# A change to a kernel

A Trainium2 kernel in Tile for eight cores. Each change is traced through the code before it is run; then its result is given, and at the end why.

## The inputs

From the reference program:

~~~python
D_MODEL = 1024
BATCH = 1
SEQ = 256
DEPTH = 2
N_BRANCH = 4
BRANCH_WIDTH = 256
SGU_HEADS = 4
SGU_HEAD_DIM = BRANCH_WIDTH // SGU_HEADS
SGU_CHUNK = 128
CONV_WIDTH = 3
POOL_WINDOWS = (2, 4, 8, 16)
POOL_GROUPS = len(POOL_WINDOWS)
POOL_GROUP_DIM = BRANCH_WIDTH // POOL_GROUPS
GLA_HEADS = 4
GLA_DK = 32
GLA_DV = BRANCH_WIDTH // GLA_HEADS
GLA_RANK = 16
GLA_TAU = 16.0
GLA_CHUNK = 64
D_FF = 2816
N_EXPERTS = 8
TOP_K = 2
EPS = 1e-6
A_COLS = 2 * BRANCH_WIDTH
B_COLS = 3 * BRANCH_WIDTH
C_COLS = BRANCH_WIDTH
D_COLS = 2 * GLA_HEADS * GLA_DK + 2 * GLA_HEADS * GLA_DV + GLA_RANK
G_COLS = N_BRANCH * D_MODEL
IN_COLS = A_COLS + B_COLS + C_COLS + D_COLS + G_COLS
SPLITS = (A_COLS, A_COLS + B_COLS, A_COLS + B_COLS + C_COLS, A_COLS + B_COLS + C_COLS + D_COLS)
N_DENSE = (DEPTH + 1) // 2
N_MOE = DEPTH // 2
kernel_name = "hybrid_gated_multimixer_moe_trunk"
~~~

The reference program's inputs, by name, type and shape, before any split over the cores:

~~~text
x: bfloat16 [1, 256, 1024]
norm_mix: bfloat16 [2, 1024]
w_in: bfloat16 [2, 1024, 6416]
b_gate: bfloat16 [2, 4, 1024]
sgu_w: bfloat16 [2, 4, 128, 128]
sgu_b: bfloat16 [2, 4, 128]
sgu_norm: bfloat16 [2, 256]
conv_w: bfloat16 [2, 3, 256]
conv_b: bfloat16 [2, 256]
pool_w: bfloat16 [2, 4, 64, 64]
pool_scale: bfloat16 [2, 256]
gla_wg2: bfloat16 [2, 16, 128]
gla_bg: bfloat16 [2, 128]
gla_norm: bfloat16 [2, 64]
branch_proj: bfloat16 [2, 4, 256, 1024]
w_out: bfloat16 [2, 1024, 1024]
norm_ffn: bfloat16 [2, 1024]
ffn_w1: bfloat16 [1, 1024, 2816]
ffn_w3: bfloat16 [1, 1024, 2816]
ffn_w2: bfloat16 [1, 2816, 1024]
moe_router: bfloat16 [1, 1024, 8]
moe_w1: bfloat16 [1, 8, 1024, 2816]
moe_w3: bfloat16 [1, 8, 1024, 2816]
moe_w2: bfloat16 [1, 8, 2816, 1024]
final_norm: bfloat16 [1024]
~~~

## The kernel

This version passes the check below. Parts that the changes do not touch are left out, as marked.

~~~python
import ml_dtypes
import numpy as np
import concourse.bass as bass
from concourse import mybir
BF = mybir.dt.bfloat16
HF = mybir.dt.float16
F32 = mybir.dt.float32
ACT = mybir.ActivationFunctionType
OP = mybir.AluOpType
AX = mybir.AxisListType
GROUPS = [list(range(8))]
EPS = 1e-6
SH = ("core_a", "core_b", "hbm")
S, D, F = 256, 1024, 2816
FL = F // 8
CAP = 128
A0, B0, C0, D0, G0 = 0, 512, 1280, 1536, 2320
ET = mybir.EngineType
I32 = mybir.dt.int32
def input_shard_spec():
    return {
        "norm_ffn": (None, SH),
# ... lines 23 to 37 left out
def _tables():
    p = np.arange(128)[:, None]
    f = np.arange(128)[None, :]
    ident = (p == f).astype(np.float32)
    ones = np.ones((128, 128), np.float32)
    upper = (p <= f).astype(np.float32)
    iota = np.broadcast_to(np.arange(256)[None, :], (128, 256))
    rep = (p % 32 == f % 32).astype(np.float32)
    const = np.concatenate([ident, ones, upper, iota, rep], axis=1)
    band = np.zeros((8, 128, 2, 256), np.float32)
    for r in range(8):
# ... lines 49 to 56 left out
def kernel(tc, ins, outs):
    nc = tc.nc
    with tc.manual_schedule(engines={ET.SP, ET.PE, ET.Activation, ET.DVE, ET.Pool}):
        _kernel(tc, nc, ins, outs[0])
def _kernel(tc, nc, ins, out):
# ... lines 62 to 65 left out
    def dep(a, b, sync=False):
        cls = mybir.DependencyClass.Sync if sync else mybir.DependencyClass.NoSync
        tc.add_manual_dep(a.ins, b.ins.name, mybir.DependencyInfo(cls, mybir.DependencyReason.DATA), reason="order")
    def flip(q):
        return q + 1 - (q % 2) * 2
    import contextlib
    with contextlib.ExitStack() as st:
        cpool = st.enter_context(tc.sbuf_pool(name="cpool", bufs=1))
        wpool = st.enter_context(tc.sbuf_pool(name="wpool", bufs=1))
        apool = st.enter_context(tc.sbuf_pool(name="apool", bufs=1))
        tpool = st.enter_context(tc.sbuf_pool(name="tpool", bufs=1))
        tf = st.enter_context(tc.sbuf_pool(name="tf", bufs=12))
        tb = st.enter_context(tc.sbuf_pool(name="tb", bufs=7))
        psum = st.enter_context(tc.psum_pool(name="psum", bufs=8))
        def ps(name, dtype=F32):
            return psum.tile([128, 512 if dtype == F32 else 1024], dtype, name=name, tag="ps")
        def tft(name):
            return tf.tile([128, S], F32, name=name, tag="tf")
        stream = []
        LEAD = 1.8
        def wdma(out_, in_, us, gate=True):
            d = sp.dma_start(out=out_, in_=in_)
            if gate:
                t, j = 0.0, len(stream) - 1
                while j >= 0 and t < LEAD:
                    t += stream[j][1]
                    j -= 1
                if j >= 0:
                    dep(d, stream[j][0], sync=True)
            stream.append((d, us))
            return d
        def load_branch_w(l):
            w = ins["w_in"][l].rearrange("(k p) n -> p k n", p=128)
            wb = wpool.tile([128, 8, 448], BF, name=f"wb{l}", tag="wb")
            pool_e.memset(wb[:, :, 144:160], 0.0)
            def ld(a, z, src, n=None):
                wdma(wb[:, :, a:z], w[:, :, src if n is None else bass.ds(src, n)], 0.73 if z - a > 32 else 0.45, l > 0)
            h, own, oth = pid_s // 2, pid_s * 32, flip(pid_s) * 32
            ld(128, 144, slice(D0 + 768, D0 + 784))
# ... lines 105 to 117 left out
        def load_gate_w(l):
            w = ins["w_in"][l].rearrange("(k p) n -> p k n", p=128)
            wg = wpool.tile([128, 4, 8, 128], BF, name=f"wg{l}", tag="wg")
            for i in range(4):
                for j in range(2):
                    load_small(1)
                    wdma(
                        wg[:, i, 4 * j : 4 * j + 4], w[:, 4 * j : 4 * j + 4, bass.ds(pid_s * 128 + (G0 + i * D), 128)], 0.73
                    )
            return wg
        def load_proj_w(l):
            wp = wpool.tile([128, 8, 128], BF, name=f"wp{l}", tag="wp")
            for i in range(4):
                wdma(wp[32 * i : 32 * i + 32], ins["branch_proj"][l, i].rearrange("(r c) n -> c r n", c=32), 0.36)
            return wp
        def load_out_w(l):
            t = wpool.tile([128, 8, 128], BF, name=f"wo{l}", tag="wo")
            v_ = ins["w_out"][l].rearrange("(k p) n -> p k n", p=128)
            return t, [(t[:, 4 * j : 4 * j + 4], v_[:, 4 * j : 4 * j + 4], 0.73) for j in range(2)]
        x_tok = apool.tile([128, 2, D], BF, name="x_tok", tag="big1")
        const = cpool.tile([128, const_np.shape[1]], HF, name="const")
# ... lines 139 to 142 left out
        pid_g = pool_e.partition_id()
        ident = const[:, 0:128]
        ones = const[:, 128:256]
        upper = const[:, 256:384]
# ... lines 147 to 149 left out
        mh = cpool.tile([128, 2], F32, name="mh")
        dve.memset(mh[:], -0.5)
        warm = cpool.tile([128, 1], F32, name="warm")
        dve.memset(warm[:], 0.0)
        zer = cpool.tile([128, S], F32, name="zer")
        dve.memset(zer[:], 0.0)
        rown = cpool.tile([8, 128], BF, name="rown")
        act.dma_start(out=rown[:], in_=ins["norm_mix"][0].rearrange("(k p) -> k p", p=128))
        rowa = cpool.tile([10, 128], BF, name="rowa")
        rowb = cpool.tile([12, 128], BF, name="rowb")
        rowc = cpool.tile([5, 128], BF, name="rowc")
        wb, wg, wp, wo = [None, None], [None, None], [None, None], [None, None]
        wg2 = cpool.tile([16, 2, 32], BF, name="wg2")
        band = cpool.tile([128, 2, 256], HF, name="band")
        sgw = cpool.tile([128, 2, 128], BF, name="sgw")
        sgb = cpool.tile([1, 2, 128], BF, name="sgb")
        sgn = cpool.tile([128, 2, 32], BF, name="sgn")
        pw = cpool.tile([64, 2, 32], BF, name="pw")
        rt = cpool.tile([128, 8], BF, name="rt")
        oh8 = cpool.tile([128, 8], HF, name="oh8")
        x_own = apool.tile([128, 2, 128], BF, name="x_own")
        wg2r = cpool.tile([16, 2, 4, 32], BF, name="wg2r")
        cx = cpool.tile([128, S + 2], HF, name="cx")
        cs = cpool.tile([128, 2], F32, name="cs")
        halfc = cpool.tile([128, 2, 32], BF, name="halfc")
        ident32 = cpool.tile([128, 128], F32, name="ident32")
        ones32 = cpool.tile([128, 128], F32, name="ones32")
# ... lines 177 to 191 left out
        wb[0] = load_branch_w(0)
        pool_e.tensor_copy(ident32[:], ident)
        pool_e.tensor_copy(wg2r[:], wg2[:].unsqueeze(2).broadcast_to([16, 2, 4, 32]))
        with nc.allow_non_contiguous_dma(reason="small parameter loads"):
# ... lines 196 to 211 left out
        def load_small(n):
            with nc.allow_non_contiguous_dma(reason="small parameter loads"):
                for _ in range(min(n, len(small))):
                    o_, i_ = small.pop(0)
                    sp.dma_start(out=o_, in_=i_)
        sp.dma_start(out=x_own[:], in_=ins["x"][0][:, bass.ds(pid_s * 128, 128)].rearrange("(n p) d -> p n d", p=128))
        wg[0] = load_gate_w(0)
        load_small(100)
        wp[0] = load_proj_w(0)
        zdum = zer[:].bitcast(HF)
        def keep_warm(n):
            p = ps("pdum")
            for _ in range(n):
                pe.matmul(p[:, 0:512], zdum[:, 0:128], zdum[:, 0:512], start=True, stop=True)
        act.activation(warm[:], warm[:], ACT.Softplus)
        keep_warm(8)
        identb = cpool.tile([128, 128], BF, name="identb")
        dve.tensor_copy(identb[:], ident)
        pta = ps("pta", BF)
        pe.transpose(pta[:, 0:8], rown[:], identb[0:8, 0:8])
        g0f = cpool.tile([128, 8], F32, name="g0f")
        dve.tensor_copy(g0f[:], pta[:, 0:8])
        ss0 = cpool.tile([128, 2], F32, name="ss0")
        junk = apool.tile([128, D], BF, name="junk", tag="junk")
        act.activation(junk[:], x_tok[:, 0], ACT.Square, accum_out=ss0[:, 0:1])
        act.activation(junk[:], x_tok[:, 1], ACT.Square, accum_out=ss0[:, 1:2])
        hT = apool.tile([128, 8, S], HF, name="hT0", tag="xa")
        pts = [ps(f"pt{kk}", BF) for kk in range(2)]
# ... lines 240 to 243 left out
        for k in range(8):
            a = (k % 4) * 256
            if k >= 6:
                act.activation(hT[:, k], pts[k // 4][:, a : a + 256], ACT.Copy, scale=g0f[:, k : k + 1])
            else:
                dve.tensor_scalar(hT[:, k], pts[k // 4][:, a : a + 256], g0f[:, k : k + 1], None, OP.mult)
        def make_r(name, ss):
            r = tpool.tile([128, 6], F32, name=f"r_{name}", tag="r4")
            dve.tensor_scalar(r[:, 0:2], ss, 1.0 / D, EPS, OP.mult, OP.add)
            pool_e.tensor_tensor(r[:, 0:2], r[:, 0:2], mh[:], OP.pow)
            dve.tensor_scalar(r[:, 4:6], ss, EPS / D, EPS * EPS, OP.mult, OP.add)
            dg = None
            if name != "f0":
                dg = tft(f"dg_{name}")
                dve.tensor_scalar(dg[:, 0:128], ident32[:], r[:, 0:1], None, OP.mult)
                act.activation(dg[:, 128:256], ident32[:], ACT.Copy, scale=r[:, 1:2])
            dve.tensor_tensor(r[:, 2:4], r[:, 0:2], r[:, 0:2], OP.mult)
            return r, dg
        def make_prb(name, dg):
            p = ps(f"prb_{name}")
            pe.matmul(p[:, 0:S], ones32[:], dg[:], start=True, stop=True)
            return p
        def make_rb(name, p):
            rb = tpool.tile([128, S], F32, name=f"rb_{name}", tag="rb")
            act.copy(rb[:], p[:, 0:S])
            return rb
        class Group:
            def __init__(self, *outs):
                self.outs = outs
                self.block = tc.collective(replica_groups=GROUPS, shared_outs=[o[:] for o in outs], sems=len(outs))
                self.cc = self.block.__enter__()
            def send(self, i, src, pat):
                if pat.startswith("all"):
                    return self.cc.remote_dma_broadcast_einops(
                        self.outs[i][:].rearrange("p r f -> p (r f)"),
                        src[:].rearrange("p r f -> p (r f)"),
                        remote_sem=self.cc.sems[i],
                        rearrange="R p (S f) -> S p (R f)",
                    )
                return self.cc.remote_dma_broadcast_einops(self.outs[i][:], src, remote_sem=self.cc.sems[i], repeat=pat)
            def wait(self, i, inc):
                self.cc.wait_inc(self.cc.sems[i], inc, acquire=[self.outs[i][:]])
                return self.outs[i]
            def allgather(self, i, src):
                return self.wait(i, self.send(i, src, "R p f -> S p R f"))
            def alltoall(self, i, src):
                return self.wait(i, self.send(i, src, "all"))
            def close(self):
                self.block.__exit__(None, None, None)
        def dest(name, tag, f=S, dtype=HF):
            return apool.tile([128, 8, f], dtype, name=name, tag=tag)
        def dest_s(name, w_=1):
            return apool.tile([128, 8, 2, w_], F32, name=f"ssa_{name}", tag=f"ssa{w_}")
        spin = cpool.tile([128, 1], F32, name="spin")
        def norm_exchange(name, gcol, grp, base, route=False, sums_first=False, warmers=8):
            xg = tb.tile([128, S], HF, name=f"xg_{name}", tag="tb")
            dve.tensor_scalar(xg[:], xres[:], pf[:, gcol : gcol + 1], None, OP.mult)
            sq = tb.tile([128, S], BF, name=f"sq_{name}", tag="tb")
            act.activation(sq[:], xres[:], ACT.Square)
            w_ = 9 if route else 1
            p1 = ps(f"pss_{name}")
            p1v = p1[:, 0 : 2 * w_].rearrange("p (n e) -> p n e", n=2)
            if route:
                ptt = ps("pxt", HF)
                for n in range(2):
                    pe.matmul(p1v[:, n, 1:9], xg[:, n * 128 : n * 128 + 128], rt[:], start=True, stop=True)
                for n in range(2):
                    pe.transpose(ptt[:, n * 128 : n * 128 + 128], xg[:, n * 128 : n * 128 + 128], ident)
                xg = tpool.tile([128, 2, 128], HF, name="xtk")
                dve.tensor_copy(xg[:], ptt[:, 0:256].rearrange("p (n f) -> p n f", n=2))
            for n in range(2):
                pe.matmul(p1v[:, n, 0:1], sq[:, n * 128 : n * 128 + 128], ones[:, 0:1], start=True, stop=True)
            keep_warm(warmers)
            ss1 = tpool.tile([128, 2, w_], F32, name=f"ss1_{name}", tag="ss1")
            sums = dve.tensor_copy(ss1[:], p1v)
            pat = "R p n f -> S p n R f" if route else "R p f -> S p R f"
            def send_x():
                return grp.send(base, xg[:], pat)
            def send_s():
                return grp.send(base + 1, ss1[:], "R p n f -> S p R n f")
            if route or sums_first:
# ... lines 325 to 328 left out
                xa = grp.wait(base, i0)
            else:
                i0 = send_x()
                i1 = send_s()
# ... lines 333 to 336 left out
            ss = tpool.tile([128, 2, w_], F32, name=f"ss_{name}", tag="ss")
# ... lines 338 to 341 left out
        scT = cpool.tile([128, 2, S], HF, name="scT")
        sgwT, cdiag = [None, None], [None, None]
        C_G2, C_GG = 2.0 * 0.7978845608028654 * 0.044715, 1.0 / 0.044715
        def prep_bias():
            ptb = ps("ptb", BF)
            pe.transpose(ptb[:, 0:10], rowa[:], identb[0:10, 0:10])
            hbs = cpool.tile([128, 10], F32, name="hbs")
            dve.tensor_scalar(hbs[:, 0:2], ptb[:, 0:2], -1.0, None, OP.mult)
            dve.tensor_scalar(hbs[:, 2:10], ptb[:, 2:10], 0.5, None, OP.mult)
            return hbs
        pf = cpool.tile([128, 17], F32, name="pf")
        def prep_branch():
# ... lines 354 to 358 left out
            cd = cpool.tile([128, 6, 32], BF, name="cdiag")
            dve.tensor_tensor(
                cd[32:64],
                ident[32:64, 32:64].unsqueeze(1).broadcast_to([32, 6, 32]),
                pf[32:64, 2:8].unsqueeze(2).broadcast_to([32, 6, 32]),
                OP.mult,
            )
            t = cpool.tile([128, 2, 128], BF, name="sgwT")
# ... lines 367 to 375 left out
        def prep_gains():
            ptb = ps("ptd", BF)
            pe.transpose(ptb[:, 0:5], rowc[:], identb[0:5, 0:5])
            dve.tensor_copy(pf[:, 12:17], ptb[:, 0:5])
        hbs = xres = None
        def mixer(l, hT, r, dg, grp):
            nonlocal hbs, xres
            b, g = wb[l], wg[l]
            def tgroup(name, lhs, m):
                p = ps(name)
                for k in range(8):
                    pe.matmul(p[0:m, 0:S], lhs(k), hT[:, k], start=(k == 0), stop=(k == 7))
                return p
            y = apool.tile([128, S], HF, name=f"y{l}", tag="y")
            sg = apool.tile([128, 4, S], HF, name=f"sg{l}", tag="sg")
# ... lines 391 to 397 left out
            kq = tb.tile([128, S], HF, name=f"kq{l}", tag="tb")
            if l:
                rb = make_rb(f"m{l}", prb)
            act.copy(kq[64:128], p4[64:128, 0:S])
            if not l:
                rb = make_rb(f"m{l}", prb)
            glr = tpool.tile([16, S], HF, name=f"glr{l}", tag="glr")
# ... lines 405 to 408 left out
            for j in range(2):
                a = 64 + 32 * j
                pkq.append(ps(f"pkq{l}_{j}"))
                pe.matmul(pkq[j][:, 0:S], rep4[a : a + 32], kq[a : a + 32], start=True, stop=True, tile_position=(a, 0))
            pk, pq = pkq
            pv = ps(f"pv{l}")
            pvv = pv[:, 0:384].rearrange("p (n c) -> p n c", n=2)
            def pv_mm(n):
                for k in range(8):
                    pe.matmul(
                        pvv[:, n], hT[:, k, n * 128 : n * 128 + 128], b[:, k, 256:448], start=(k == 0), stop=(k == 7)
                    )
            pv_mm(0)
            pg = ps(f"pg{l}")
            pe.matmul(pg[:, 0:S], wg2r[:, l].rearrange("p a c -> p (a c)"), glr[:], start=True, stop=True)
            spl = tft(f"spl{l}")
            act.activation(spl[:], pg[:, 0:S], ACT.Softplus, scale=-1.0, bias=hbs[:, l : l + 1])
            act.activation(warm[:], warm[:], ACT.Tanh)
            pv_mm(1)
# ... lines 428 to 433 left out
            e1 = tft(f"e1{l}")
            act.activation(e1[:], cum[:], ACT.Exp, scale=1.0 / 16, bias=cs[:, 0:1])
            e2 = tft(f"e2{l}")
            act.activation(e2[:], cum[:], ACT.Exp, scale=-1.0 / 16, bias=cs[:, 1:2])
            vz = tpool.tile([128, 2, 128], HF, name=f"vz{l}", tag="vz")
            for n in range(2):
                dve.tensor_scalar(vz[:, n], pvv[:, n, 0:128], r[:, n : n + 1], None, OP.mult)
            v = vz[:, :, 0:64]
            vq = tpool.tile([128, 2, 64], F32, name=f"vq{l}", tag="vq")
# ... lines 443 to 447 left out
            gv = tpool.tile([128, 2, 64], HF, name=f"gv{l}", tag="gv")
            for n in range(2):
                act.activation(gv[:, n], pvv[:, n, 128:192], ACT.Copy, scale=r[:, 2 + n : 3 + n])
            if l == 0:
                pool_e.tensor_tensor(sgn[:], sgn[:], halfc[:], OP.mult)
            dve.scalar_tensor_tensor(vq[:], vq[:], C_GG, v, OP.add, OP.mult)
            act.activation(vq[:], vq[:], ACT.Tanh, scale=C_G2 / 2)
            if l == 0:
                prep_branch()
# ... lines 457 to 459 left out
            v2 = tpool.tile([128, 2, 64], F32, name=f"v2{l}", tag="v2")
            dve.scalar_tensor_tensor(v2[:], vq[:], 1.0, v, OP.add, OP.mult)
            nv = tpool.tile([128, 2], F32, name=f"nv{l}", tag="nv")
            nrm = tpool.tile([128, 2], F32, name=f"nrm{l}", tag="nrm")
            jk = tpool.tile([128, 64], F32, name=f"jk{l}", tag="jk")
            uq = tft(f"uq{l}")
            def gate_mm(i):
                return tgroup(f"pgate{l}_{i}", lambda k: g[:, i, k], 128)
            def gate_part(i, p, ks):
                for k in ks:
                    pe.matmul(p[:, 0:S], g[:, i, k], hT[:, k], start=(k == 0), stop=(k == 7))
            def gate_ev(i, p):
                gs = tft(f"gs{l}_{i}")
                dve.tensor_tensor(gs[:], p[:, 0:S], rb[:], OP.mult)
                c = 2 + 4 * l + i
                act.activation(sg[:, i], gs[:], ACT.Tanh, scale=0.5, bias=hbs[:, c : c + 1])
            pg0 = gate_mm(0)
            pcs = []
            for n in range(4):
                pc = ps(f"pc{l}_{n}")
                pcs.append(pc)
                for s_ in range(n // 2 + 1):
                    m_ = 64 if n % 2 == 0 and s_ == n // 2 else 128
                    pe.matmul(
                        pc[0:m_, s_ * 64 : s_ * 64 + 64],
                        khat[32 * n : 32 * n + 32, s_ * 128 : s_ * 128 + m_],
                        qdec[32 * n : 32 * n + 32, 64 * n : 64 * n + 64],
                        start=True,
                        stop=True,
                        tile_position=(32 * n, 0),
                    )
            dve.tensor_tensor(scT[0:64, 0, 0:64], pcs[0][0:64, 0:64], upper[0:64, 0:64], OP.mult)
            dve.tensor_tensor(scT[:, 0, 64:128], pcs[1][:, 0:64], upper[:, 64:128], OP.mult)
            act.copy(scT[:, 0, 128:192], pcs[2][:, 0:64])
            for n in range(2):
                act.activation(jk[:], v2[:, n], ACT.Square, accum_out=nv[:, n : n + 1])
# ... lines 496 to 502 left out
            th = tft(f"th{l}")
            act.activation(th[:], p1s[:], ACT.Tanh, scale=0.5)
            pg1 = ps(f"pgate{l}_1")
            gate_part(1, pg1, range(4))
            pm = ps(f"pm{l}")
            for n in range(2):
                pe.matmul(pm[0:32, n * 128 : n * 128 + 128], ones[0:1, 0:32], sgb[:, l], start=(n == 0), stop=False)
            po = ps(f"po{l}")
            pe.matmul(po[:, 0:64], scT[:, 0, 0:128], gv[:, 0], start=True, stop=True)
            pe.matmul(po[:, 64:128], scT[:, 0, 128:256], gv[:, 0], start=True, stop=False)
            pe.matmul(po[:, 64:128], scT[:, 1, 128:256], gv[:, 1], start=False, stop=True)
            for n in range(2):
                act.activation(jk[:], po[:, n * 64 : n * 64 + 64], ACT.Square, accum_out=nrm[:, n : n + 1])
            dve.scalar_tensor_tensor(uq[0:32], uq[0:32], C_GG, p1s[0:32], OP.add, OP.mult)
            dve.scalar_tensor_tensor(nrm[:], nrm[:], 1.0 / 64, r[:, 4:6], OP.mult, OP.add)
            pool_e.tensor_tensor(nrm[:], nrm[:], mh[:], OP.pow)
            act.activation(th[0:32], uq[0:32], ACT.Tanh, scale=C_G2 / 2)
            pcv = ps(f"pcv{l}")
            for i in range(3):
# ... lines 522 to 528 left out
            pl = tpool.tile([64, S], HF, name=f"pl{l}", tag="pl")
            act.copy(pl[:], pp[0:64, 0:S])
            vn = tpool.tile([128, 2, 32], HF, name=f"vn{l}", tag="vn")
            for n in range(2):
                dve.scalar_tensor_tensor(vn[:, n], v2[:, n, 0:32], nv[:, n : n + 1], sgn[:, l], OP.mult, OP.mult)
            dve.scalar_tensor_tensor(y[32:64], pcv[32:64, 0:S], pf[32:64, l : l + 1], p1s[64:96], OP.add, OP.mult)
            for n in range(2):
                pe.matmul(pm[0:32, n * 128 : n * 128 + 128], vn[:, n], sgwT[l], start=False, stop=(n == 1))
            ur = tft(f"ur{l}")
            dve.scalar_tensor_tensor(ur[:], th[:], 1.0, p1s[:], OP.add, OP.mult)
            on = tpool.tile([128, 2, 32], HF, name=f"on{l}", tag="on")
            for n in range(2):
                act.activation(on[:, n], po[:, n * 64 : n * 64 + 32], ACT.Copy, scale=nrm[:, n : n + 1])
            gate_part(1, pg1, range(6, 7))
            pp2 = ps(f"pp2{l}")
            pe.matmul(pp2[64:96, 0:S], pw[:, l], pl[:], start=True, stop=True, tile_position=(0, 64))
            gate_part(1, pg1, range(7, 8))
            pg2 = ps(f"pgate{l}_2")
            gate_part(2, pg2, range(2))
            po2 = ps(f"po2{l}")
            for n in range(2):
                pe.matmul(po2[96:128, n * 128 : n * 128 + 128], on[:, n], ident, start=True, stop=True, tile_position=(0, 96))
            act.activation(y[64:96], pp2[64:96, 0:S], ACT.Copy, scale=pf[64:96, 8 + l : 9 + l])
            dve.tensor_scalar(ur[96:128], ur[96:128], pf[96:128, 10 + l : 11 + l], 0.5, OP.mult, OP.mult)
            dve.scalar_tensor_tensor(y[0:32], pm[0:32, 0:S], UFAC, ur[0:32], OP.mult, OP.mult)
# ... lines 554 to 575 left out
            mm = [tb.tile([128, S], HF, name=f"m{l}_{i}", tag="tb") for i in range(4)]
            for i in range(2, 4):
                act.copy(mm[i][:], pj[i][:, 0:S])
            for i in range(2):
                dve.scalar_tensor_tensor(mm[i][:], sg[:, i], 1.0, pj[i][:, 0:S], OP.add, OP.mult)
# ... lines 581 to 584 left out
            mg = tb.tile([128, S], HF, name=f"mg{l}", tag="tb")
# ... lines 586 to 588 left out
            if l == 0:
                xres = apool.tile([128, S], F32, name="xres")
                pt = ps("ptx", BF)
                for n in range(2):
                    pe.transpose(pt[:, n * 128 : n * 128 + 128], x_own[:, n], identb[:])
                act.copy(xres[:], pt[:, 0:256])
                prep_gains()
            keep_warm(8)
            pd = ps("pdum")
            for _ in range(10):
                pe.matmul(pd[:, 0:S], zdum[:, 0:128], mg[:], start=True, stop=True)
            ma = grp.allgather(1, mg[:])
            pw_ = ps(f"pwo{l}")
            for rr in range(8):
                pe.matmul(pw_[:, 0:S], wo[l][:, rr], ma[:, rr], start=(rr == 0), stop=(rr == 7))
            dve.scalar_tensor_tensor(xres[:], pw_[:, 0:S], 0.5, xres[:], OP.mult, OP.add)
        UFAC = 0.5
        w1 = wpool.tile([128, 8, FL], BF, name="w1", tag="fw1")
        w3 = wpool.tile([128, 8, FL], BF, name="w3", tag="fw3")
# ... lines 608 to 614 left out
        w2r = wpool.tile([128, 3, D], BF, name="w2r", tag="fw2")
# ... lines 616 to 618 left out
        def fload(n):
            for _ in range(min(n, len(fq))):
                wdma(*fq.pop(0))
        mw1 = wpool.tile([128, 8, F], BF, name="mw1")
        mw3 = wpool.tile([128, 8, F], BF, name="mw3")
# ... lines 624 to 634 left out
        def mload(n, after=None):
            for _ in range(min(n, len(mlist))):
                d = wdma(*mlist.pop(0))
                if after is not None:
                    dep(d, after, sync=True)
                    after = None
        r0, dg0 = make_r("x", ss0[:])
# ... lines 642 to 652 left out
        wb[1] = load_branch_w(1)
        grp = Group(dest("ya0", "ya"), dest("ma0", "ma"), dest("xa_f0", "big1"), dest_s("f0"))
        mixer(0, hT, r0, dg0, grp)
        xa, _, r, dg = norm_exchange("f0", 14, grp, 2, warmers=5)
        grp = Group(dest("fin", "ya"), dest("xa_m1", "xa"), dest_s("m1"))
        rh = tpool.tile([128, 4], F32, name="rh")
        dve.tensor_scalar(rh[:], r[:, 0:4], 0.5, None, OP.mult)
        def ffn_mm(n, w):
            p = ps("pff")
            for k in range(8):
                pe.matmul(p[:, 0:FL], xa[:, k, n * 128 : n * 128 + 128], w[:, k], start=(k == 0), stop=(k == 7))
            return p
        fth = apool.tile([128, 2, FL], F32, name="fth", tag="ma")
        fav = apool.tile([128, 2, FL], HF, name="fav", tag="junk")
        favt = apool.tile([128, 2, 3, 128], HF, name="favt", tag="sg")
        def ffn_u(n, pa):
            th = fth[:, n]
            act.activation(th, pa[:, 0:FL], ACT.Tanh, scale=rh[:, n : n + 1])
            dve.scalar_tensor_tensor(th, th, 1.0, pa[:, 0:FL], OP.add, OP.mult)
            return th
        def ffn_v(n, u, pb_):
            av = fav[:, n]
            dve.scalar_tensor_tensor(av, u, rh[:, 2 + n : 3 + n], pb_[:, 0:FL], OP.mult, OP.mult)
            return av
        def ffn_t(n, av):
            p = ps(f"pav{n}", HF)
            for i, m in pieces:
                pe.transpose(p[0:m, i * 128 : i * 128 + 128], av[:, i * 128 : i * 128 + m], ident)
            t = favt[:, n]
            dve.tensor_copy(t[:, 0:2], p[:, 0:256].rearrange("p (i t) -> p i t", i=2))
            act.copy(t[0:96, 2], p[0:96, 256:384])
            return t
        def ffn_out(n, t, ds_):
            for d in ds_:
                for i, m in pieces:
                    a = (d % 2) * 256 + n * 128
                    pe.matmul(
                        pfs[d // 2][:, a : a + 128],
                        w2r[0:m, i, d * 128 : d * 128 + 128],
                        t[0:m, i],
                        start=(n == 0 and i == 0 and d % 2 == 0),
                        stop=(n == 1 and i == 2 and d % 2 == 1),
                    )
        pa0, pb0 = ffn_mm(0, w1), ffn_mm(0, w3)
# ... lines 697 to 708 left out
        fpart = apool.tile([128, 8, S], HF, name="fpart", tag="big2")
        for q in range(4):
            for a, z in ((0, 2),) if q < 3 else ((0, 1), (1, 2)):
                o_ = fpart[:, 2 * q + a : 2 * q + z]
                i_ = pfs[q][:, a * 256 : z * 256].rearrange("p (a t) -> p a t", t=256)
                if (q + a) % 2 == 0:
                    act.copy(o_, i_)
                else:
                    dve.tensor_copy(o_, i_)
        wg[1] = load_gate_w(1)
        wp[1] = load_proj_w(1)
        wo[1], wol = load_out_w(1)
        wdma(*wol[0])
        mlist.insert(0, wol[1])
        fin = grp.alltoall(0, fpart)
        act.activation(warm[:], warm[:], ACT.Softplus)
        keep_warm(8)
        po = ps("pffn")
        for rr in range(8):
            pe.matmul(po[:, 0:S], ident, fin[:, rr], start=(rr == 0), stop=(rr == 7))
        dve.tensor_tensor(xres[:], xres[:], po[:, 0:S], OP.add)
        xa, sums, r, dg = norm_exchange("m1", 13, grp, 1, sums_first=True)
        grp = Group(
            dest("ya1", "ya"),
            dest("ma1", "ma"),
            apool.tile([128, 2, 8, 128], HF, name="xta", tag="big1"),
            dest_s("f1", 9),
        )
        mload(13, sums)
        mixer(1, xa, r, dg, grp)
        xta, lgs, sums = norm_exchange("f1", 15, grp, 2, route=True, warmers=0)
        pos_p = ps("ppos")
        banks = [ps(f"pe{i}") for i in range(6)]
        def zero(i):
            pe.matmul(banks[i][:, 0:512], zdum[:, 0:128], zdum[:, 0:512], start=True, stop=True)
        for i in range(6):
            zero(i)
        mload(100, sums)
        mw2 = []
        for i, t in enumerate(("mw2_0", "mw2_1", "fw1", "fw3", "fw2", "wb", "mw2_6", "wg")):
            a, z = (i * 3, min(22, i * 3 + 3)) if t != "mw2_6" else (18, 20)
            if t == "wg":
                a, z = 20, 22
            t = wpool.tile([128, z - a, D], BF, name=f"mw2_{i}", tag=t)
            step = 1 if i == 7 else 2
            for q in range(0, z - a, step):
                n = min(step, z - a - q)
                wdma(t[:, q : q + n], m2v[:, a + q : a + q + n], 0.74 * n)
            mw2 += [t[:, q] for q in range(z - a)]
        rs = tpool.tile([128, 2], F32, name="rs")
        dve.tensor_scalar(rs[:], lgs[:, :, 0], 1.0 / D, EPS, OP.mult, OP.add)
        pool_e.tensor_tensor(rs[:], rs[:], mh[:], OP.pow)
        grp = Group(apool.tile([CAP, 8, 128], HF, name="pr_all", tag="ya"))
        lg = lgs[:, :, 1:9]
        lgm = tpool.tile([128, 2, 8], F32, name="lgm")
        dve.tensor_tensor(lgm[:], lg, oh8[:].unsqueeze(1).broadcast_to([128, 2, 8]), OP.mult)
        own = tpool.tile([128, 2], F32, name="own")
        dve.tensor_reduce(own[:], lgm[:], AX.X, OP.add)
        top = tpool.tile([128, 2, 8], F32, name="top")
        wk = tpool.tile([128, 2, 9], F32, name="wk")
        cmb = tpool.tile([128, 2], F32, name="cmb")
        msk = tpool.tile([128, 2], F32, name="msk")
        mskb = tpool.tile([128, 2], HF, name="mskb")
        for n in range(2):
            dve.max(top[:, n], lg[:, n, 0:8])
        dve.tensor_tensor(msk[:], own[:], top[:, :, 1], OP.is_ge)
        dve.tensor_copy(mskb[:], msk[:])
        pe.matmul(pos_p[:, 2:3], ones, mskb[:, 0:1], start=True, stop=False)
        pe.matmul(pos_p[:, 2:3], ones, mskb[:, 1:2], start=False, stop=True)
        pe.matmul(pos_p[:, 0:1], upper, mskb[:, 0:1], start=True, stop=True)
        pe.matmul(pos_p[:, 1:2], ones, mskb[:, 0:1], start=True, stop=False)
        pe.matmul(pos_p[:, 1:2], upper, mskb[:, 1:2], start=False, stop=True)
        pos = tpool.tile([128, 2], F32, name="pos")
        dve.tensor_scalar(pos[:], pos_p[:, 0:2], -1.0, None, OP.add)
        sr = tpool.tile([128, 2, CAP], HF, name="sr")
        sc = tpool.tile([128, 2, CAP], HF, name="sc")
        rm = tpool.tile([128, 2], F32, name="rm")
        dve.tensor_tensor(rm[:], rs[:, 0:2], msk[:], OP.mult)
        def one_hot(out_, p_, w_):
            for n in range(2):
                dve.tensor_scalar(out_[:, n], iota[:, 0:CAP], p_[:, n : n + 1], w_[:, n : n + 1], OP.is_equal, OP.mult)
        one_hot(sr, pos, rm)
        cnt = tpool.tile([128, 1], I32, name="cnt")
        dve.tensor_scalar(cnt[:, 0:1], pos_p[:, 2:3], 1.0, float(CAP), OP.max, OP.min)
        ncol = pe.value_load(cnt[0:1, 0:1], min_val=1, max_val=CAP)
        shape = pe.shape_register(0)
        pe.move_shape([shape], [[(1, ncol)]])
        he = apool.tile([128, 8, CAP], BF, name="he", tag="junk")
        xtf = xta[:].rearrange("p n r f -> p n (r f)")
        def gather(sel):
            for k4 in range(4):
                pge = banks[k4][:, 256 : 256 + 2 * CAP]
                for a in range(2):
                    k = k4 * 2 + a
                    for n in range(2):
                        pe.matmul(
                            pge[:, a * CAP : a * CAP + CAP],
                            xtf[:, n, k * 128 : k * 128 + 128],
                            sel[:, n],
                            start=(n == 0),
                            stop=(n == 1),
                        )
                o_ = he[:, k4 * 2 : k4 * 2 + 2]
                i_ = pge.rearrange("p (a c) -> p a c", a=2)
                if k4 % 2 == 0:
                    dve.tensor_copy(o_, i_)
                else:
                    act.copy(o_, i_)
        gather(sr)
        msk8 = tpool.tile([128, 2, 8], F32, name="msk8")
        mskb8 = tpool.tile([128, 2, 8], HF, name="mskb8")
        pos8 = tpool.tile([128, 2, 8], F32, name="pos8")
        most = tpool.tile([128, 1], I32, name="most")
        sc8 = apool.tile([128, 8, 2, CAP], HF, name="sc8", tag="xa")
        cT8 = apool.tile([CAP, 8, S], HF, name="cT8", tag="big2")
        pos8_p = ps("ppos8")
        p8 = pos8_p[:, 0:24].rearrange("p (n e) -> p n e", n=3)
        def weights(step):
            if step == 0:
                dve.tensor_tensor(wk[:, :, 0:8], lg, top[:, :, 0:1].broadcast_to([128, 2, 8]), OP.subtract)
                dve.tensor_tensor(wk[:, :, 8:9], top[:, :, 1:2], top[:, :, 0:1], OP.subtract)
                dve.tensor_tensor(wk[:], wk[:], rs[:].unsqueeze(2).broadcast_to([128, 2, 9]), OP.mult)
                act.activation(wk[:], wk[:], ACT.Exp)
                dve.tensor_tensor(msk8[:], lg, top[:, :, 1:2].broadcast_to([128, 2, 8]), OP.is_ge)
                dve.tensor_copy(mskb8[:], msk8[:])
            elif step == 1:
                pe.matmul(p8[:, 0], upper, mskb8[:, 0], start=True, stop=False)
                pe.matmul(p8[:, 1], ones, mskb8[:, 0], start=False, stop=False)
                pe.matmul(p8[:, 1], upper, mskb8[:, 1], start=False, stop=False)
                for n in range(2):
                    pe.matmul(p8[:, 2], ones, mskb8[:, n], start=False, stop=(n == 1))
            elif step == 2:
                dve.tensor_scalar(pos8[:], p8[:, 0:2], -1.0, None, OP.add)
                dve.tensor_reduce(most[:], p8[:, 2], AX.X, OP.max)
                dve.tensor_scalar(wk[:, :, 8:9], wk[:, :, 8:9], 1.0, None, OP.add)
                dve.reciprocal(wk[:, :, 8:9], wk[:, :, 8:9])
                dve.tensor_tensor(wk[:, :, 0:8], wk[:, :, 0:8], wk[:, :, 8:9].broadcast_to([128, 2, 8]), OP.mult)
                dve.tensor_tensor(wk[:, :, 0:8], wk[:, :, 0:8], msk8[:], OP.mult)
                dve.tensor_tensor(lgm[:], wk[:, :, 0:8], oh8[:].unsqueeze(1).broadcast_to([128, 2, 8]), OP.mult)
                dve.tensor_reduce(cmb[:], lgm[:], AX.X, OP.add)
            else:
                for e in range(8):
                    for n in range(2):
                        dve.tensor_scalar(
                            sc8[:, e, n],
                            iota[:, 0:CAP],
                            pos8[:, n, e : e + 1],
                            wk[:, n, e : e + 1],
                            OP.is_equal,
                            OP.mult,
                        )
        cT = tpool.tile([CAP, S], HF, name="cT")
        def combine_matrix(cT_, sc_):
            pct = ps("pct", HF)
            for n in range(2):
                pe.transpose(pct[0:CAP, n * 128 : n * 128 + 128], sc_[:, n], ident)
            act.activation(cT_, pct[0:CAP, 0:S], ACT.Copy, scale=0.5)
        ae0 = apool.tile([128, 16, CAP], HF, name="ae0", tag="hT")
        ae1 = apool.tile([128, 6, CAP], HF, name="ae1")
        ae = [ae0[:, i] if i < 16 else ae1[:, i - 16] for i in range(22)]
        ye = apool.tile([CAP, 8, 128], HF, name="ye", tag="sg")
        def hidden(w1_, w3_, ae_, pa, pb_, counted):
            for p, w in ((pa, w1_), (pb_, w3_)):
                for k in range(8):
                    o_, i_ = p[:, 0:CAP], he[:, k]
                    if counted:
                        o_, i_ = o_.shape_from_register(shape), i_.shape_from_register(shape)
                    pe.matmul(o_, w(k), i_, start=(k == 0), stop=(k == 7))
            sl = tpool.tile([128, CAP], F32, name="esl", tag=f"esl{hidden.turn % 2}")
            hidden.turn += 1
            act.activation(sl[:], pa[:, 0:CAP], ACT.Tanh, scale=0.5)
            dve.scalar_tensor_tensor(sl[:], sl[:], 1.0, pa[:, 0:CAP], OP.add, OP.mult)
            dve.tensor_tensor(ae_, sl[:], pb_[:, 0:CAP], OP.mult)
        hidden.turn = 0
        def up(py, js):
            for i, j in js:
                pe.matmul(py[j][0:CAP, 0:512], ae[i], mw2[i][:, j * 512 : j * 512 + 512], start=(i == 0), stop=(i == 21))
        def ye_out(py, ye):
            for q in range(4):
                o_ = ye[q // 2][:, q % 2 * 2 : q % 2 * 2 + 2]
                i_ = py[q // 2][0:CAP, q % 2 * 256 : q % 2 * 256 + 256].rearrange("p (r f) -> p r f", r=2)
                if q % 2 == 0:
                    dve.tensor_copy(o_, i_)
                else:
                    act.copy(o_, i_)
        def scatter(part, ye):
            for m2 in range(4):
                pq = ps(f"psc{m2}")
                for a in range(2):
                    pe.matmul(pq[:, a * 256 : a * 256 + 256], ye[m2 // 2][:, m2 % 2 * 2 + a], cT[:], start=True, stop=True)
                o_ = part[:, m2 * 2 : m2 * 2 + 2]
                i_ = pq[:, 0:512].rearrange("p (a t) -> p a t", a=2)
                if m2 % 2 == 0:
                    dve.tensor_copy(o_, i_)
                else:
                    act.copy(o_, i_)
        for i in range(22):
            cols = slice(i * 128, i * 128 + 128)
            hidden(
                lambda k: mw1[:, k, cols], lambda k: mw3[:, k, cols], ae[i], banks[2 * ((i + 1) % 3)], banks[2 * ((i + 1) % 3) + 1], True
            )
            if i in (3, 4, 6, 21):
                weights({3: 0, 4: 1, 6: 2, 21: 3}[i])
        py = [ps("py0"), ps("py1")]
        for i in range(22):
            up(py, [(i, j) for j in range(2)])
            if 8 <= i < 16:
                combine_matrix(cT8[:, i - 8], sc8[:, i - 8])
        ye_out(py, [ye[:, 0:4], ye[:, 4:8]])
        pr_all = grp.alltoall(0, ye)
        grp.close()
        total = nc.values_load(most[0:1, 0:1], min_val=0, max_val=S)
        for q in range(1, -(-S // CAP)):
            with tc.If(total > q * CAP):
                dve.tensor_scalar(pos[:], pos[:], -float(CAP), None, OP.add)
                one_hot(sr, pos, rm)
                one_hot(sc, pos, cmb)
                combine_matrix(cT[:], sc)
                banks[:] = [ps(f"pge{i}") for i in range(4)]
                gather(sr)
                aeb = apool.tile([128, 16, CAP], HF, name=f"aeb{q}", tag="hT")
                for t, n0, n1 in ((aeb, 0, 16), (ae1, 16, 22)):
                    with tc.For_i(n0, n1) as i:
                        hidden(
                            lambda k: mw1[:, k, bass.ds(i * 128, 128)],
                            lambda k: mw3[:, k, bass.ds(i * 128, 128)],
                            t[:, bass.ds(i - n0, 1)].rearrange("p o c -> p (o c)"),
                            ps("pe0"),
                            ps("pe1"),
                            False,
                        )
                ae[0:16] = [aeb[:, i] for i in range(16)]
                pyb = [ps("pyb0"), ps("pyb1")]
                up(pyb, [(i, j) for i in range(22) for j in range(2)])
                yeb = [tf.tile([CAP, 4, 128], HF, name=f"yeb{q}_{j}", tag="tf") for j in range(2)]
                ye_out(pyb, yeb)
                part = apool.tile([128, 8, S], HF, name=f"part{q}", tag="xa")
                scatter(part, yeb)
                grp = Group(dest(f"pm_all{q}", "hT"))
                pm_all = grp.alltoall(0, part)
                grp.close()
                pf_ = ps("pmore")
                for e in range(8):
                    pe.matmul(pf_[:, 0:S], ident, pm_all[:, e], start=(e == 0), stop=(e == 7))
                dve.tensor_tensor(xres[:], xres[:], pf_[:, 0:S], OP.add)
        grp = Group(
            dest("pa0", "ma", 128),
            dest("pa1", "xa", 128),
            dest_s("fin"),
        )
        pf_ = ps("pfin")
        for e in range(8):
            pe.matmul(pf_[:, 0:S], pr_all[:, e], cT8[:, e], start=(e == 0), stop=(e == 7))
        dve.tensor_tensor(xres[:], xres[:], pf_[:, 0:S], OP.add)
        xg = tb.tile([128, S], HF, name="xgf", tag="tb")
        dve.tensor_scalar(xg[:], xres[:], pf[:, 16:17], None, OP.mult)
        sq = tb.tile([128, S], BF, name="sqf", tag="tb")
        act.activation(sq[:], xres[:], ACT.Square)
        pss = ps("pssf")
        for n in range(2):
            pe.matmul(pss[:, n : n + 1], sq[:, n * 128 : n * 128 + 128], ones[:, 0:1], start=True, stop=True)
        ptx = ps("ptf", HF)
        for n in range(2):
            pe.transpose(ptx[:, n * 128 : n * 128 + 128], xg[:, n * 128 : n * 128 + 128], ident)
        pays = tpool.tile([128, 2, 1], F32, name="pays")
        act.copy(pays[:, :, 0], pss[:, 0:2])
        pay = tb.tile([128, 2, 128], HF, name="pay", tag="tb")
        for n in range(2):
            dve.tensor_copy(pay[:, n], ptx[:, n * 128 : n * 128 + 128])
        i2 = grp.send(2, pays[:], "R p n f -> S p R n f")
        ix = [grp.send(n, pay[:, n], "R p f -> S p R f") for n in range(2)]
        ssa = grp.wait(2, i2)
        ssf = tpool.tile([128, 2], F32, name="ssf")
        dve.tensor_reduce(ssf[:], ssa[:, :, :, 0].rearrange("p r n -> p n r"), AX.X, OP.add)
        rf = tpool.tile([128, 2], F32, name="rf")
        dve.tensor_scalar(rf[:], ssf[:], 1.0 / D, EPS, OP.mult, OP.add)
        pool_e.tensor_tensor(rf[:], rf[:], mh[:], OP.pow)
        ot = apool.tile([128, 2, 8, 128], BF, name="ot", tag="big1")
        for n in range(2):
            pa = grp.wait(n, ix[n])
            dve.tensor_scalar(ot[:, n, 0:4], pa[:, 0:4], rf[:, n : n + 1], None, OP.mult)
            act.activation(ot[:, n, 4:8], pa[:, 4:8], ACT.Copy, scale=rf[:, n : n + 1])
            if n == 0:
                pool_e.memset(spin[:], 0.0)
        grp.close()
        for n in range(2):
            (sp if n == 0 else act).dma_start(
                out=out[0, n * 128 : n * 128 + 128, :], in_=ot[:, n].rearrange("p r f -> p (r f)")
            )
~~~

## The check

Each version is built for the chip and then run in the instruction-level simulator with its race detector on. The run must end, and the outputs must be finite and agree with the reference within bounds. A version can fail by a data race, a semaphore race, a deadlock, NaN or inf, wrong values, a read of memory that it has not written, or a refusal by the build. The simulator fills memory that was never written with NaN and refuses most reads of bytes that still belong to an earlier tile. Tile gives a tile its slot at its first write; tiles of one tag take their slots in the order in which the code first writes them, while other ready work may be reordered; a deadlock over slots is found when the kernel is built.

## Change 1, to the kernel above

~~~diff
--- before.py
+++ after.py
@@ -750,7 +750,7 @@
             if t == "wg":
                 a, z = 20, 22
             t = wpool.tile([128, z - a, D], BF, name=f"mw2_{i}", tag=t)
-            step = 1 if i == 7 else 2
+            step = 1 if i >= 6 else 2
             for q in range(0, z - a, step):
                 n = min(step, z - a - q)
                 wdma(t[:, q : q + n], m2v[:, a + q : a + q + n], 0.74 * n)
@@ -863,8 +863,8 @@
             for n in range(2):
                 pe.transpose(pct[0:CAP, n * 128 : n * 128 + 128], sc_[:, n], ident)
             act.activation(cT_, pct[0:CAP, 0:S], ACT.Copy, scale=0.5)
-        ae0 = apool.tile([128, 16, CAP], HF, name="ae0", tag="hT")
-        ae1 = apool.tile([128, 6, CAP], HF, name="ae1")
+        ae0 = apool.tile([128, 16, CAP], BF, name="ae0", tag="hT")
+        ae1 = apool.tile([128, 6, CAP], BF, name="ae1")
         ae = [ae0[:, i] if i < 16 else ae1[:, i - 16] for i in range(22)]
         ye = apool.tile([CAP, 8, 128], HF, name="ye", tag="sg")
         def hidden(w1_, w3_, ae_, pa, pb_, counted):
@@ -880,17 +880,12 @@
             dve.scalar_tensor_tensor(sl[:], sl[:], 1.0, pa[:, 0:CAP], OP.add, OP.mult)
             dve.tensor_tensor(ae_, sl[:], pb_[:, 0:CAP], OP.mult)
         hidden.turn = 0
-        def up(py, js):
+        def up(py, js, first=0):
             for i, j in js:
-                pe.matmul(py[j][0:CAP, 0:512], ae[i], mw2[i][:, j * 512 : j * 512 + 512], start=(i == 0), stop=(i == 21))
+                pe.matmul(py[j][0:CAP, 0:512], ae[i], mw2[i][:, j * 512 : j * 512 + 512], start=(i == first), stop=(i == 21))
         def ye_out(py, ye):
-            for q in range(4):
-                o_ = ye[q // 2][:, q % 2 * 2 : q % 2 * 2 + 2]
-                i_ = py[q // 2][0:CAP, q % 2 * 256 : q % 2 * 256 + 256].rearrange("p (r f) -> p r f", r=2)
-                if q % 2 == 0:
-                    dve.tensor_copy(o_, i_)
-                else:
-                    act.copy(o_, i_)
+            dve.tensor_copy(ye[0], py[0][0:CAP, 0:512].rearrange("p (r f) -> p r f", r=4))
+            act.copy(ye[1], py[1][0:CAP, 0:512].rearrange("p (r f) -> p r f", r=4))
         def scatter(part, ye):
             for m2 in range(4):
                 pq = ps(f"psc{m2}")
@@ -909,13 +904,30 @@
             )
             if i in (3, 4, 6, 21):
                 weights({3: 0, 4: 1, 6: 2, 21: 3}[i])
+        NT = 16
+        yt = [ps("yt0"), ps("yt1")]
+        for p in yt:
+            pe.matmul(p[:, 0:512], zdum[:, 0:128], zdum[:, 0:512], start=True, stop=False)
+        for i in range(NT):
+            for m in range(8):
+                o_ = yt[m // 4][:, m % 4 * CAP : m % 4 * CAP + CAP].shape_from_register(shape)
+                i_ = ae[i].shape_from_register(shape)
+                pe.matmul(o_, mw2[i][:, m * 128 : m * 128 + 128], i_, start=False, stop=(i == NT - 1))
+        yts = apool.tile([128, 8, CAP], HF, name="yts", tag="junk")
+        dve.tensor_copy(yts[:, 0:4], yt[0][:, 0 : 4 * CAP].rearrange("p (m c) -> p m c", m=4))
+        act.copy(yts[:, 4:8], yt[1][:, 0 : 4 * CAP].rearrange("p (m c) -> p m c", m=4))
         py = [ps("py0"), ps("py1")]
-        for i in range(22):
-            up(py, [(i, j) for j in range(2)])
-            if 8 <= i < 16:
-                combine_matrix(cT8[:, i - 8], sc8[:, i - 8])
+        for i in range(NT, 22):
+            up(py, [(i, j) for j in range(2)], NT)
+            if i == NT + 2:
+                for m in range(8):
+                    pe.matmul(
+                        py[m // 4][0:CAP, m % 4 * 128 : m % 4 * 128 + 128], yts[:, m], ident, start=False, stop=False
+                    )
         ye_out(py, [ye[:, 0:4], ye[:, 4:8]])
         pr_all = grp.alltoall(0, ye)
+        for e in range(8):
+            combine_matrix(cT8[:, e], sc8[:, e])
         grp.close()
         total = nc.values_load(most[0:1, 0:1], min_val=0, max_val=S)
         for q in range(1, -(-S // CAP)):
@@ -926,7 +938,7 @@
                 combine_matrix(cT[:], sc)
                 banks[:] = [ps(f"pge{i}") for i in range(4)]
                 gather(sr)
-                aeb = apool.tile([128, 16, CAP], HF, name=f"aeb{q}", tag="hT")
+                aeb = apool.tile([128, 16, CAP], BF, name=f"aeb{q}", tag="hT")
                 for t, n0, n1 in ((aeb, 0, 16), (ae1, 16, 22)):
                     with tc.For_i(n0, n1) as i:
                         hidden(
@@ -956,6 +968,7 @@
             dest("pa1", "xa", 128),
             dest_s("fin"),
         )
+        keep_warm(4)
         pf_ = ps("pfin")
         for e in range(8):
             pe.matmul(pf_[:, 0:S], pr_all[:, e], cT8[:, e], start=(e == 0), stop=(e == 7))
@@ -986,8 +999,8 @@
         ot = apool.tile([128, 2, 8, 128], BF, name="ot", tag="big1")
         for n in range(2):
             pa = grp.wait(n, ix[n])
-            dve.tensor_scalar(ot[:, n, 0:4], pa[:, 0:4], rf[:, n : n + 1], None, OP.mult)
-            act.activation(ot[:, n, 4:8], pa[:, 4:8], ACT.Copy, scale=rf[:, n : n + 1])
+            dve.tensor_scalar(ot[:, n, 0:6], pa[:, 0:6], rf[:, n : n + 1], None, OP.mult)
+            act.activation(ot[:, n, 6:8], pa[:, 6:8], ACT.Copy, scale=rf[:, n : n + 1])
             if n == 0:
                 pool_e.memset(spin[:], 0.0)
         grp.close()
~~~

### Trace

1. The diff, hunk by hunk.
 - `step = 1 if i >= 6`: tile `mw2_6` (2 slices) is loaded by two DMAs instead of one.
 - `ae0`, `ae1`: HF becomes BF; tag `hT` and the untagged `ae1` keep their byte sizes.
 - `up` takes `first`; `ye_out` writes whole halves, `ye[0]` by DVE and `ye[1]` by ACT.
 - New block: PSUM tiles `yt0`, `yt1` (tag `ps`), one zeroing matmul each, 16 x 8 matmuls of register-given width, SBUF tile `yts` [128,8,128] HF in tag `junk`, two evacuations, then `py` from i = 16..21 plus eight identity matmuls.
 - `combine_matrix` moves after the `alltoall`.
 - `aeb` becomes BF; `keep_warm(4)` comes before `pfin`; the final `ot` split goes from 4/4 to 6/2.

2. Weight DMA. For i = 6, a, z = 18, 20, so q = 0, 1 with n = 1: `t[:, 0:1]` from `m2v[:, 18:19]`, then `t[:, 1:2]` from `m2v[:, 19:20]`. The same bytes are covered and `mw2` still gets 22 entries. The extra entry in `stream` only adds a pacing dependency on an older DMA. That closes.

3. Dtype. `hidden` writes `ae_` through `dve.tensor_tensor(ae_, sl[:], pb_[:, 0:CAP], OP.mult)`. Only one input is in PSUM and the output is in SBUF, so BF is legal. All readers multiply `ae[i]` by BF `mw2`. The loss against HF is 3 mantissa bits, small beside the BF weights.

4. Transposed product. For i = 0, m = 0: stationary `mw2[0][:, 0:128]` [K=128 hidden, 128 model columns], moving `ae[0]` [128, ncol], output `yt[0][:, 0:ncol]`. For m = 5: `yt[1][:, 128:128+ncol]`. For i = 15, m = 7: `yt[1][:, 384:384+ncol]` with stop. Each tile is 512 fp32 = 2048 B, one bank. Could the first `start=False` meet clear bits, or columns above ncol be unwritten? The line `pe.matmul(p[:, 0:512], ..., start=True, stop=False)` writes zeros to all 512 columns and sets every bit, so each later matmul adds, and columns ncol..127 read as 0. The Trainium skill's PSUM page states that a matmul without first_mm adds where the bit is set, and that last_mm has no observable effect; the early stops at i = 15 therefore harm nothing on the chip.

5. PSUM slots. Before the block eight tiles of tag `ps` were made: `ppos`, six `pe` banks, `ppos8`. `ppos` was last read for `pos` and `cnt`, and `ppos8` in `weights(2)` at i = 6. The six banks end with `hidden` 21, since the If block rebinds `banks[:]` before its `gather`. Hence `yt0`, `yt1`, `py0`, `py1` find slots, and the `pct` tiles follow. No cycle over PSUM here.

6. Second half of the product. `up(py, ..., NT)` sets start at i = 16, over 512 columns of each bank. At i = 18 the eight matmuls use stationary `yts[:, m]` [128 model, 128 tokens] and moving `ident`, giving tokens x model columns at `m % 4 * 128` of `py[m // 4]`. The sum is then ae[0..15] through `yts` plus ae[16..21] directly, and the stop is at i = 21. Arithmetically right, with an HF rounding of half the sum.

7. The storage of `yts`. `yts = apool.tile([128, 8, CAP], HF, name="yts", tag="junk")`. Pool `apool` has `bufs=1`, so tag `junk` has one slot. Its earlier tiles are `junk`, `fav` and `he = apool.tile([128, 8, CAP], BF, name="he", tag="junk")`; 2048 B each at most, so size is no matter. Is `he` finished when `yts` is first written? In the straight-line code its last reader is `hidden` 21 (`i_ = p[:, 0:CAP], he[:, k]`). But `gather` and `hidden` close over the same name, and `he` is assigned once. Inside `with tc.If(total > q * CAP):`, which is traced for q = 1 since -(-256 // 128) = 2, `gather(sr)` writes `he[:, k4 * 2 : k4 * 2 + 2]` and the two `For_i` loops read `he[:, k]`. Those are accesses to the old tile, later in the program. No fresh `he` is made there, unlike `aeb`, `banks` and `yeb`, which are.

8. Does a later use of an old tile necessarily block? The release of a tile depends on all its accessors, so `he` is released only after the If block's matmuls. An early first write of a successor can be harmless if its engine has nothing that the old tile's users need: `wb[1]`'s memset is traced before `mixer(0)` reads `wb[0]`, and only Pool and the loads stand behind it. For `yts` the test is whether the waiting engine feeds the users of `he`.
 - DVE: `dve.tensor_copy(yts[:, 0:4], yt[0]...)` waits for the release of `he`.
 - Behind it on DVE: `ye_out`'s copy, then in the If block `pos`, `one_hot(sr, pos, rm)` and half of `gather`'s copies into `he`.
 - PE: the matmuls with `yts[:, m]` wait for that copy; `gather`'s matmuls and the loops' `hidden` matmuls, the readers that must release `he`, stand behind them under `tc.manual_schedule` with PE and DVE listed.
 The data dependencies alone also make a ring: `he`'s copies follow `gather(sr)`, which needs the If block's `one_hot`, later on DVE than the blocked copy. Reordering offers no way out for an If unit with later collectives either.

9. Could the runtime condition save it? `total` may stay at or below 128, so that the block is skipped. The accessors are recorded when the block is traced, and the slot is given at build time, so the branch value plays no part. The cycle is therefore met on any data.

10. `ye_out` in the If block receives `yeb`, a list of two tiles, and now executes `dve.tensor_copy(ye[0], ...)` without `[:]`, where the old code sliced. For the main path `ye[:, 0:4]` is an access pattern. Whether a bare tile is taken as an operand is not shown by any printed line, and the Trainium skill does not say; this stays a lesser doubt about a refusal at tracing. Shapes agree: [128, 4, 128] on both sides.

11. Moved `combine_matrix`. `sc8` is written by `weights(3)` at i = 21 and read afterwards; `cT8` (tag `big2`, after `fpart`) is written before `pfin` reads it. `part` (tag `xa`) follows `sc8`'s last read, which still precedes the If block. The placement before `grp.close()` adds PE and ACT work that needs no remote data. It closes.

12. Tail. `keep_warm(4)` allocates a fresh `pdum`, reads only `zdum`, and is evacuated by nobody, as in its other calls. The `ot` split covers rows 0..5 by DVE and 6..7 by ACT, disjoint and complete for both n.

13. Weighing. The arithmetic holds up. The first-ranked fault is the one slot of tag `junk`: `yts` needs it while `he` is still held for the overflow block, whose instructions stand behind the users of `yts` on DVE and PE. It holds on every schedule and should surface when the kernel is built, as a slot deadlock. The bare tile operand ranks second as a mere possibility.

Verdict before the run: it deadlocks (chance of passing: 4 in 100).

### Result

The version deadlocked.

~~~text
concourse.bass_interp.DeadlockException: Deadlock detected!
Tile yts_1910 (needed by I-1911, InstTensorCopy from kernel.py::917) is waiting for a slot of tag 'junk' of pool 'apool' (bufs=1); all of that tag's slots are held by he_1271.
If the tiles on a line above must be live at the same time, raise bufs= for their tag or give some of them another tag.
Core 0, ins I-1921, InstMatmult from kernel.py::924 deadlocked waiting for instruction I-1911, InstTensorCopy from kernel.py::917 to complete in instruction I-1921
Core 0, ins I-1922, InstMatmult from kernel.py::924 deadlocked waiting for instruction I-1911, InstTensorCopy from kernel.py::917 to complete in instruction I-1922
Core 0, ins I-1922, InstMatmult from kernel.py::924 deadlocked waiting for instruction I-1921, InstMatmult from kernel.py::924 to start in instruction I-1922
Core 0, ins I-1923, InstMatmult from kernel.py::924 deadlocked waiting for instruction I-1922, InstMatmult from kernel.py::924 to start in instruction I-1923
Core 0, ins I-1924, InstMatmult from kernel.py::924 deadlocked waiting for instruction I-1923, InstMatmu
~~~

## Why change 1 failed

Another version passed the same check. Against the failing version:

~~~diff
--- before.py
+++ after.py
@@ -912,8 +912,8 @@
             for m in range(8):
                 o_ = yt[m // 4][:, m % 4 * CAP : m % 4 * CAP + CAP].shape_from_register(shape)
                 i_ = ae[i].shape_from_register(shape)
-                pe.matmul(o_, mw2[i][:, m * 128 : m * 128 + 128], i_, start=False, stop=(i == NT - 1))
-        yts = apool.tile([128, 8, CAP], HF, name="yts", tag="junk")
+                pe.matmul(o_, mw2[i][:, m * 128 : m * 128 + 128], i_, start=False, stop=(i == NT - 1 and m % 4 == 3))
+        yts = apool.tile([128, 8, CAP], HF, name="yts", tag="ma")
         dve.tensor_copy(yts[:, 0:4], yt[0][:, 0 : 4 * CAP].rearrange("p (m c) -> p m c", m=4))
         act.copy(yts[:, 4:8], yt[1][:, 0 : 4 * CAP].rearrange("p (m c) -> p m c", m=4))
         py = [ps("py0"), ps("py1")]
~~~

The failing version gives `yts` the tag `junk`: `yts = apool.tile([128, 8, CAP], HF, name="yts", tag="junk")`. `apool` has `bufs=1`, and `he` owns that slot.

`he` is created once, yet the overflow block still uses it. It is traced for q = 1, since -(-256 // 128) = 2. There `gather(sr)` writes `he` and the `For_i` loops' `hidden` calls read it, so its release comes after them. `yts`'s first write, I-1911, needs the slot before that. The copy is on DVE, ahead of the block's `one_hot`; the matmuls reading `yts[:, m]` (I-1921 and I-1922, with I-1923 behind I-1922) wait for it on PE, ahead of the block's matmuls. Hence the release waits for work behind the blocked copy. The message names the tile, holder and copy; the rest of the ring is read from the code.

The deciding rule, one live tile per slot, comes from the message; the use of `he` after it comes from the code.

The repair's `tag="ma"` removes the fault and is a cure: `ma1` is last read in `mixer(1)`, the overflow block takes no `ma` tile, and `pa0` follows `yts`'s readers. The `stop` edit plays no part in a wait for an SBUF slot; the Trainium skill says last_mm has no observable effect on the chip. The base kernel was protected because no `junk` tile followed `he`.

On a chip. The build stops while the instructions are being ordered, so no program exists and nothing reaches a chip.

The trace in hindsight. Step 7 decided it, by finding `he` still used in the overflow block while `yts` takes its slot; step 8 then placed the waiting work on DVE and PE. The message names that tile, holder and copy.

Step 8's reason does not carry "The data dependencies alone also make a ring": the ring it gives needs DVE queue order, by its own words "later on DVE than the blocked copy". Its remark on `wb[1]` rests partly on left-out reads in `mixer`, and its last sentence, on reordering an If unit, is a guess.

Step 10's doubt about the bare tile in `ye_out` is settled for the build: the passing version keeps those lines. The numbers recount correctly: 2048 B for `junk` and `he`, a range bound of 2 and so the one trip q = 1, eight PSUM tiles. Step 6's "half the sum" is loose: it is 16 of the 22 terms.

To carry over. When a new tile takes a tag of a one-slot pool, list every access to that tag's earlier tile, including those made through closures in a conditional block traced later, and check that none comes after the new tile's first write, unless nothing that such an access needs stands behind that write.
